# A change to a kernel

A Trainium2 kernel in Tile for eight cores. Each change is traced through the code before it is run; then its result is given, and at the end why.

## The inputs

From the reference program:

~~~python
D_MODEL = 1024
BATCH = 1
SEQ = 256
DEPTH = 2
D_MIX = D_MODEL
GLA_HEADS = 4
GLA_DV = 64
GLA_DK = GLA_DV // 2
GLA_GATE_RANK = 16
GLA_TAU = 16.0
GLA_CHUNK = 64
CONV_CH = D_MIX // 4
CONV_WIDTH = 31
SWA_Q_HEADS = 8
SWA_KV_HEADS = 2
SWA_HEAD_DIM = 64
SWA_WINDOW = 128
SWA_BLOCK = 128
D_FF = 2816
RMS_EPS = 1e-6
LN_EPS = 1e-5
kernel_name = "hybrid_gla_conformer_swa_macaron"
_drawn_inputs = setup_float32
def setup_float32(seed: int = 0) -> dict:
    key = jax.random.key(0)
    ks = jax.random.split(key, 16)
    f32 = jnp.float32
    d_in = sum(_in_proj_widths())
    nrm = lambda k, shape, scale: jax.random.normal(k, shape, f32) * scale
    return {
        "x": jax.random.normal(ks[0], (BATCH, SEQ, D_MODEL), f32),
        "norm_g": 1.0 + nrm(ks[1], (DEPTH, 6, D_MODEL), 0.05),
        "ffn_w_gate": nrm(ks[2], (DEPTH, 2, D_MODEL, D_FF), D_MODEL ** -0.5),
        "ffn_w_up": nrm(ks[3], (DEPTH, 2, D_MODEL, D_FF), D_MODEL ** -0.5),
        "ffn_w_down": nrm(ks[4], (DEPTH, 2, D_FF, D_MODEL), D_FF ** -0.5),
        "w_in": nrm(ks[5], (DEPTH, D_MODEL, d_in), D_MODEL ** -0.5),
        "gla_w_gate2": nrm(ks[6], (DEPTH, GLA_GATE_RANK, GLA_HEADS * GLA_DK), GLA_GATE_RANK ** -0.5),
        "gla_b_gate": nrm(ks[7], (DEPTH, GLA_HEADS * GLA_DK), 0.1),
        "gla_norm_g": 1.0 + nrm(ks[8], (DEPTH, GLA_HEADS, GLA_DV), 0.05),
        "conv_w": nrm(ks[9], (DEPTH, CONV_WIDTH, CONV_CH), CONV_WIDTH ** -0.5),
        "conv_b": nrm(ks[10], (DEPTH, CONV_CH), 0.02),
        "conv_ln_g": 1.0 + nrm(ks[11], (DEPTH, CONV_CH), 0.05),
        "conv_ln_b": nrm(ks[12], (DEPTH, CONV_CH), 0.02),
        "swa_sinks": nrm(ks[13], (DEPTH, SWA_Q_HEADS), 0.5),
        "w_out": nrm(ks[14], (DEPTH, D_MIX, D_MODEL), D_MIX ** -0.5),
    }
def setup_float32(seed=0):
    import zlib
    import numpy as np
    out = dict(_drawn_inputs(seed))
    spreads = {}
    factors = {'conv_ln_b': 4.034}
    for name, (base, spread) in spreads.items():
        noise = np.random.default_rng([zlib.crc32(name.encode()), seed]).standard_normal(out[name].shape)
        drawn = base * np.exp(spread * noise) if base else spread * noise
        out[name] = __import__('jax').numpy.asarray(drawn.astype(out[name].dtype))
    for name, factor in factors.items():
        out[name] = (out[name] * factor).astype(out[name].dtype)
    return out
def setup_inputs():
    return {k: jnp.asarray(v).astype(jnp.bfloat16) for k, v in setup_float32(0).items()}
~~~

## The kernel

This version passes the check below. Lines that stand in the diff are not repeated here, as marked.

~~~python
import numpy as np
import ml_dtypes
from concourse import mybir
import concourse.bass as bass
BF = mybir.dt.bfloat16
F32 = mybir.dt.float32
AF = mybir.ActivationFunctionType
OP = mybir.AluOpType
AX8 = ("core_a", "core_b", "hbm")
AX4 = ("core_a", "core_b")
G8 = [list(range(8))]
CH = [(0, 128), (128, 128), (256, 96)]
SYNC = mybir.DependencyInfo(mybir.DependencyClass.Sync, mybir.DependencyReason.DATA)
def input_shard_spec():
    return {
        "ffn_w_gate": (None, None, None, AX8),
        "ffn_w_up": (None, None, None, AX8),
        "ffn_w_down": (None, None, AX8, None),
        "gla_w_gate2": (None, None, AX4),
        "gla_b_gate": (None, AX4),
        "gla_norm_g": (None, AX4, "hbm"),
        "conv_w": (None, None, AX8),
        "conv_b": (None, AX8),
        "conv_ln_g": (None, AX8),
        "conv_ln_b": (None, AX8),
        "swa_sinks": (None, AX8),
    }
def _tables():
    t = np.arange(128)
    mid = 16 * (t // 16) + 7
    blk = np.arange(8)
    le = lambda a, b: (a[:, None] <= b[None, :]).astype(np.float32)
    tk = le(t, 16 * blk + 7)[:, :, None] - le(t, t)[:, None, :]
    tk = tk * (t[None, None, :] < 16 * (blk + 1)[None, :, None])
    tq = le(t, t) - le(t, mid)
    tb = le(t, t)
    ts = (t[:, None] > t[None, :]).astype(np.float32)
    cst = np.concatenate([tk.reshape(128, 1024) / 16, tq / 16, tb / 16, ts / 16, le(t, t)], axis=1)
    qi = t[:, None]
# ... lines 40 to 46 stand in the diff
            sel[4 * g + s, s, g] = 1
    eye = np.zeros((128, 32), np.float32)
    eye[t, t % 32] = 1
    first = np.concatenate([np.eye(128), eye, np.pad(sel.reshape(32, 32), ((0, 96), (0, 0)))], axis=1)
    b = ml_dtypes.bfloat16
    return first.astype(b), cst.astype(b), bias.astype(b)
def kernel(tc, ins, outs):
    nc = tc.nc
    V, A, P, T, S = nc.vector, nc.scalar, nc.gpsimd, nc.tensor, nc.sync
    first_np, cst_np, bias_np = _tables()
    first_d = nc.inline_tensor(first_np, name="tbl_first")
    cst_d = nc.inline_tensor(cst_np, name="tbl_cst")
    bias_d = nc.inline_tensor(bias_np, name="tbl_bias")
    x_d, out_d = ins["x"], outs[0]
    with (
# ... lines 62 to 68 stand in the diff
        def tmp(shape, dt, name, bufs=2):
# ... lines 70 to 78 stand in the diff
        A.dma_start(out=first[:], in_=first_d[:, :])
        ident, eye4, selc = first[:, 0:128], first[:, 128:160], first[0:32, 160:192]
        ng = wp.tile([96, 128], BF, name="ng")
        A.dma_start(out=ng[:], in_=ins["norm_g"].rearrange("l i (c p) -> (l i c) p", p=128))
        wg, wu, wd, wd2 = {}, {}, {}, {}
        loads = {}
        def ffn_tiles(f):
            wg[f] = wp.tile([128, 8, 352], BF, name=f"wg{f}")
            wu[f] = wp.tile([128, 8, 352], BF, name=f"wu{f}")
            wd[f] = wp.tile([128, 2, 1024], BF, name=f"wd{f}")
            wd2[f] = wp.tile([96, 1024], BF, name=f"we{f}")
        def ffn_loads(f):
            l, j = f // 2, f % 2
            gd = ins["ffn_w_gate"][l, j].rearrange("(k p) f -> p k f", p=128)
            ud = ins["ffn_w_up"][l, j].rearrange("(k p) f -> p k f", p=128)
            dd = ins["ffn_w_down"][l, j]
            r = []
            for k in range(0, 8, 2):
                r.append((wg[f][:, k:k + 2, :], gd[:, k:k + 2, :]))
                r.append((wu[f][:, k:k + 2, :], ud[:, k:k + 2, :]))
            for c in range(2):
# ... lines 100 to 107 stand in the diff
        for h in range(2):
# ... lines 109 to 116 stand in the diff
            wi = ins["w_in"][l].rearrange("(k p) f -> p k f", p=128)
# ... lines 118 to 129 stand in the diff
                (wn[l][:, :, 64:96], seg(pid * 32 + 256, 32)),
                (wn[l][:, :, 96:128], seg(h * 128 + 288 - pid * 32, 32)),
            ]
            wod = ins["w_out"][l]
            r.append((wo[l][0:32, :], wod[bass.ds(pid * 32, 32), :]))
            r.append((wo[l][32:64, :], wod[bass.ds(pid * 32 + 256, 32), :]))
# ... lines 136 to 144 stand in the diff
        cw = wp.tile([32, 2, 32], BF, name="cw")
        V.memset(cw[:], 0.0)
        S.dma_start(out=cw[0:31, :, :], in_=ins["conv_w"].rearrange("l w c -> w l c"))
        pvb = wp.tile([64, 8], BF, name="pvb")
        S.dma_start(out=pvb[0:32, 0:2], in_=ins["gla_norm_g"].rearrange("l a p -> p (l a)"))
        S.dma_start(out=pvb[32:64, 2:4], in_=ins["conv_b"].rearrange("l p -> p l"))
        S.dma_start(out=pvb[32:64, 4:6], in_=ins["conv_ln_g"].rearrange("l p -> p l"))
        S.dma_start(out=pvb[32:64, 6:8], in_=ins["conv_ln_b"].rearrange("l p -> p l"))
# ... lines 153 to 160 stand in the diff
        V.memset(ones[:], 1.0 / 1024)
        one1 = wp.tile([128, 32], BF, name="one1")
        V.memset(one1[:], 1.0)
        o64 = wp.tile([64, 32], BF, name="o64")
        V.memset(o64[:], 1.0 / 64)
        onf = wp.tile([128, 32], F32, name="onf")
        V.memset(onf[:], 1.0 / 4096)
        eps6 = wp.tile([128, 1], F32, name="eps6")
        V.memset(eps6[:], 1e-6)
        eps5 = wp.tile([128, 1], F32, name="eps5")
        V.memset(eps5[:], 1e-5)
# ... lines 172 to 178 stand in the diff
            P.memset(U[l][:], 0.0)
        gn = wp.tile([128, 12, 8], F32, name="gn")
        gps = ps([128, 96], "gps")
        T.matmul(gps[:], lhsT=ng[:], rhs=ident[0:96, 0:96], start=True, stop=True)
        V.tensor_copy(gn[:].rearrange("p a c -> p (a c)"), gps[:])
        for i in (1, 5, 7, 11):
# ... lines 185 to 211 stand in the diff
        for c in range(8):
            T.matmul(xps[:, c, :], lhsT=xo[:, 128 * c:128 * c + 128], rhs=ident[0:32, 0:32], start=True, stop=True)
# ... lines 214 to 230 stand in the diff
        rs = [wp.tile([128, 256], F32, name=f"rs{i}") for i in range(4)]
        fin = [wp.tile([128, 1024], BF, name=f"fin{i}") for i in range(2)]
        queue = []
        for o, i in mix_loads(0):
            S.dma_start(out=o, in_=i)
        mix_fix(0)
        for f in (1,):
            queue += ffn_loads(f)
        queue += mix_loads(1)
        for f in (2, 3):
            queue += ffn_loads(f)
        nfix = [len(ffn_loads(1)) + len(mix_loads(1))]
        sent = [0]
        with tc.collective(
            replica_groups=G8,
            shared_outs=[t[:] for t in r1 + r2 + rs + fin],
# ... lines 247 to 301 stand in the diff
                for r in range(8):
                    T.matmul(S_[:].rearrange("p c t -> p (c t)"), lhsT=ident, rhs=src[:, r, :], start=r == 0, stop=r == 7)
                sq = tmp([128, 8, 16], BF, "sq")
                A.activation(sq[:], S_[:], AF.Square)
                yield
                gs = tmp([128, 8, 16], F32, "gs")
                V.tensor_tensor(gs[:], S_[:], bc(gn[:, gi, :], 16), OP.mult)
                ss = ps([128, 16], "ss")
# ... lines 310 to 333 stand in the diff
                s2 = ps([128, 16], "s2")
# ... lines 335 to 485 stand in the diff
                    T.matmul(ow[64:128, :], lhsT=kb[:, 0:64], rhs=ptb[:, b, :], start=b == 1 - h, stop=b == 1)
                A.activation(oc[64:128, :], ow[64:128, :], AF.Copy)
                yield
                lm = ps([128, 256], "lm")
# ... lines 490 to 511 stand in the diff
                if j == 1:
                    return mixer(h, l, b1, next(i3))
                return ffn(h, 2 * l + j // 2, b1)
            def merge(c, p, at):
                n = 0
                for _ in c:
                    n += 1
                    for a in at:
                        if a == n and p is not None:
                            next(p, None)
                if p is not None:
                    for _ in p:
                        pass
            E = mybir.EngineType
# ... lines 526 to 532 stand in the diff
                        prev = post(h, b1, 6 * (s // 3) + 2 * (s % 3) + 1, s == 5, next(i2) if s < 5 else None)
                for _ in prev:
                    pass
~~~

## The check

Each version is built for the chip and then run in the instruction-level simulator with its race detector on. The run must end, and the outputs must be finite and agree with the reference within bounds. A version can fail by a data race, a semaphore race, a deadlock, NaN or inf, wrong values, a read of memory that it has not written, or a refusal by the build. The simulator fills memory that was never written with NaN and refuses most reads of bytes that still belong to an earlier tile. Tile gives a tile its slot at its first write; tiles of one tag take their slots in the order in which the code first writes them, while other ready work may be reordered; a deadlock over slots is found when the kernel is built.

## Change 1, to the kernel above

~~~diff
--- before.py
+++ after.py
@@ -40,7 +40,7 @@
     kj = np.arange(256)[None, :]
     dist = qi - kj + 128
     ok = (dist >= 0) & (dist < 128)
-    bias = np.stack([np.where(ok, -(2.0 ** -(h + 1)) * dist, -1e30) for h in range(8)])
+    bias = np.stack([np.where(ok, (2.0 ** -(h + 1)) * dist, 1e30) for h in range(8)])
     sel = np.zeros((32, 4, 8), np.float32)
     for s in range(4):
         for g in range(8):
@@ -62,7 +62,7 @@
         tc.sbuf_pool(name="wts", bufs=1) as wp,
         tc.sbuf_pool(name="tmp", bufs=2) as tp,
         tc.psum_pool(name="ps", bufs=6) as pp,
-        tc.psum_pool(name="psd", bufs=1) as pd,
+        tc.psum_pool(name="psd", bufs=2) as pd,
     ):
         def ps(shape, name):
             return pp.tile(shape, F32, name=name, tag="ps")
@@ -70,9 +70,9 @@
             if name in ("ll", "cle", "lo", "gre", "cge"):
                 bufs = 1
             return tp.tile(shape, dt, name=name, tag=name, bufs=bufs)
-        A.preload_act_table_set("natural_log_exp_and_others")
+        A.preload_act_table_set("exp_and_others")
         pid = S.partition_id()
-        xn = [tp.tile([128, 1024], BF, name=f"xn{h}", tag=("ek", "kk")[h], bufs=1) for h in range(2)]
+        xn = [tp.tile([128, 1024], BF, name=f"xn{h}", tag=("xna", "xb2")[h], bufs=1) for h in range(2)]
         for h in range(2):
             S.dma_start(out=xn[h][:], in_=x_d[0, 128 * h:128 * h + 128, :])
         first = wp.tile([128, 192], BF, name="first")
@@ -100,8 +100,10 @@
                 r.append((wd[f][:, c, :], dd[128 * c:128 * c + 128, :]))
             r.append((wd2[f][:], dd[256:352, :]))
             return r
-        for f in range(4):
+        for f in range(2):
             ffn_tiles(f)
+        for f in range(2, 4):
+            wg[f], wu[f], wd[f], wd2[f] = wg[f - 2], wu[f - 2], wd[f - 2], wd2[f - 2]
         for o, i in ffn_loads(0):
             S.dma_start(out=o, in_=i)
         xo = wp.tile([32, 1024], BF, name="xo")
@@ -109,8 +111,8 @@
             S.dma_start(out=xo[16 * h:16 * h + 16, :], in_=x_d[0, bass.ds(pid * 16 + 128 * h, 16), :])
         wm, wr, wn, wo = [], [], [], []
         for l in range(2):
-            wm.append(wp.tile([128, 8, 240], BF, name=f"wm{l}"))
-            wr.append(wp.tile([128, 8, 2, 4, 32], BF, name=f"wr{l}"))
+            wm.append(wp.tile([128, 8, 176], BF, name=f"wm{l}"))
+            wr.append(wp.tile([128, 8, 4, 4, 32], BF, name=f"wr{l}"))
             wn.append(wp.tile([128, 8, 160], BF, name=f"wn{l}"))
             wo.append(wp.tile([128, 1024], BF, name=f"wo{l}"))
         def mix_loads(l):
@@ -118,12 +120,12 @@
             h, q = pid // 2, pid // 4
             seg = lambda off, n: wi[:, :, bass.ds(off, n)]
             r = [
+                (wm[l][:, :, 160:176], wi[:, :, 768:784]),
+                (wm[l][:, :, 128:160], seg(pid * 32 + 512, 32)),
+                (wr[l][:, :, 1, 0, :], seg(pid * 32 + 1040, 32)),
                 (wr[l][:, :, 0, 0, :], seg(pid * 32 + 784, 32)),
-                (wr[l][:, :, 1, 0, :], seg(pid * 32 + 1040, 32)),
-                (wm[l][:, :, 224:240], wi[:, :, 768:784]),
-                (wm[l][:, :, 192:224], seg(h * 32 + 128, 32)),
-                (wm[l][:, :, 160:192], seg(h * 32, 32)),
-                (wm[l][:, :, 128:160], seg(pid * 32 + 512, 32)),
+                (wr[l][:, :, 2, 0, :], seg(h * 32 + 128, 32)),
+                (wr[l][:, :, 3, 0, :], seg(h * 32, 32)),
                 (wm[l][:, :, 0:64], seg(pid * 64 + 1296, 64)),
                 (wm[l][:, :, 64:128], seg(q * 64 + 1808, 64)),
                 (wn[l][:, :, 0:64], seg(q * 64 + 1936, 64)),
@@ -136,9 +138,9 @@
             r.append((wo[l][64:128, :], wod[bass.ds(pid * 64 + 512, 64), :]))
             return r
         def mix_fix(l):
-            for j in range(2):
+            for j in (1, 0, 2, 3):
                 P.tensor_copy(wr[l][:, :, j, 1:4, :], wr[l][:, :, j, 0:1, :].broadcast_to([128, 8, 3, 32]))
-            P.tensor_copy(wn[l][:, :, 128:160], wm[l][:, :, 192:224])
+            P.tensor_copy(wn[l][:, :, 128:160], wr[l][:, :, 2, 0, :])
         cst = wp.tile([128, 1536], BF, name="cst")
         tk, tqb, tsuf, cmask = cst[:, 0:1024], cst[:, 1024:1280], cst[:, 1280:1408], cst[:, 1408:1536]
         swb = wp.tile([128, 256], BF, name="swb")
@@ -153,8 +155,8 @@
         snb = wp.tile([128, 2], BF, name="snb")
         S.dma_start(out=snb[:], in_=ins["swa_sinks"].rearrange("l a -> (l a)").partition_broadcast(128))
         g2 = wp.tile([128, 2, 32], BF, name="g2")
-        S.dma_start(out=g2[96:112, :, :], in_=ins["gla_w_gate2"].rearrange("l k f -> k l f"))
-        S.dma_start(out=g2[112:113, :, :], in_=ins["gla_b_gate"].rearrange("l f -> (l f)").rearrange("(a l f) -> a l f", a=1, l=2))
+        S.dma_start(out=g2[32:48, :, :], in_=ins["gla_w_gate2"].rearrange("l k f -> k l f"))
+        S.dma_start(out=g2[48:49, :, :], in_=ins["gla_b_gate"].rearrange("l f -> (l f)").rearrange("(a l f) -> a l f", a=1, l=2))
         S.dma_start(out=swb[:], in_=bias_d[bass.ds(pid, 1)].rearrange("a p f -> (a p) f"))
         S.dma_start(out=cst[:], in_=cst_d[:, :])
         ones = wp.tile([128, 128], BF, name="ones")
@@ -172,7 +174,7 @@
         gl = []
         for h in range(2):
             gl.append(wp.tile([128, 128], BF, name=f"gl{h}"))
-            P.memset(gl[h][96:128, :], 1.0)
+            P.memset(gl[h][32:64, :], 1.0)
         U = []
         for l in range(2):
             U.append(wp.tile([128, 288], BF, name=f"U{l}"))
@@ -185,27 +187,33 @@
             V.tensor_scalar(gn[:, i, :], gn[:, i, :], 0.5, None, OP.mult)
         def bc(g, n):
             return g.unsqueeze(2).broadcast_to([128, 8, n])
-        def rsqrt(out, in_, eps, name, rows=slice(None)):
-            n = in_.shape[-1]
-            lt = tmp([128, n], F32, name)
-            A.activation(lt[rows, :], in_, AF.Ln, bias=eps[rows, 0:1])
-            A.activation(out, lt[rows, :], AF.Exp, scale=-0.5)
+        mh = wp.tile([128, 1], F32, name="mh")
+        V.memset(mh[:], -0.5)
+        def rsqrt(out, in_, name, eps=1e-6):
+            n, p0 = in_.shape[-1], in_.shape[0]
+            t = tmp([128, n], F32, name)
+            V.tensor_scalar(t[0:p0], in_, eps, None, OP.add)
+            P.tensor_tensor(out, t[0:p0], mh[0:p0, 0:1].broadcast_to([p0, n]), OP.pow)
         hT = {}
         for h in range(2):
-            junk = tp.tile([128, 1024], BF, name="junk", tag="hc", bufs=1)
+            junk = tp.tile([128, 1024], BF, name="junk", tag=("snd", "hc")[h], bufs=(2, 1)[h])
             ssx = tmp([128, 1], F32, "ssx")
-            A.activation(junk[:], xn[h][:], AF.Square, scale=1.0 / 32, accum_out=ssx[:])
+            if h == 0:
+                A.activation(junk[:], xn[h][:], AF.Square, scale=1.0 / 32, accum_out=ssx[:])
+            else:
+                V.tensor_tensor_reduce(junk[:], xn[h][:], xn[h][:], 1.0 / 1024, 0.0, OP.mult, OP.add, ssx[:])
             rx = tmp([128, 1], F32, "rx")
-            rsqrt(rx[:], ssx[:], eps6, "lx")
-            xs = tp.tile([128, 1024], BF, name="xs", tag="snd", bufs=2)
-            V.tensor_scalar(xs[:], xn[h][:], rx[:, 0:1], None, OP.mult)
-            d = pd.tile([128, 8, 128], F32, name="d", tag="d")
+            rsqrt(rx[:], ssx[:], 'lx')
+            dx = tmp([128, 128], BF, "dx")
+            V.tensor_scalar(dx[:], ident, rx[:, 0:1], None, OP.mult)
+            da = pd.tile([128, 4, 128], F32, name="da", tag="d")
+            db = pd.tile([128, 4, 128], F32, name="db", tag="d")
             for c in range(8):
-                T.matmul(d[:, c, :], lhsT=xs[:, 128 * c:128 * c + 128], rhs=ident, start=True, stop=True)
+                T.matmul((da, db)[c // 4][:, c % 4, :], lhsT=xn[h][:, 128 * c:128 * c + 128], rhs=dx[:], start=True, stop=True)
             h0 = wp.tile([128, 8, 128], BF, name=f"h0{h}")
-            V.tensor_tensor(h0[:, 0:4, :], d[:, 0:4, :], gn[:, 0, 0:4].unsqueeze(2).broadcast_to([128, 4, 128]), OP.mult)
+            V.tensor_tensor(h0[:, 0:4, :], da[:], gn[:, 0, 0:4].unsqueeze(2).broadcast_to([128, 4, 128]), OP.mult)
             for c in range(4, 8):
-                A.activation(h0[:, c, :], d[:, c, :], AF.Copy, scale=gn[:, 0, c:c + 1])
+                A.activation(h0[:, c, :], db[:, c - 4, :], AF.Copy, scale=gn[:, 0, c:c + 1])
             hT[h] = (lambda t: (lambda k: t[:, k, :]))(h0)
         xr = [wp.tile([128, 8, 16], F32, name=f"xr{h}") for h in range(2)]
         xps = ps([128, 8, 32], "xps")
@@ -214,17 +222,22 @@
         for h in range(2):
             V.tensor_copy(xr[h][:], xps[:, :, 16 * h:16 * h + 16])
         pv = wp.tile([64, 8], F32, name="pv")
-        V.tensor_copy(pv[0:32, 0:2], pvb[0:32, 0:2])
-        V.tensor_copy(pv[32:64, 2:8], pvb[32:64, 2:8])
+        V.tensor_scalar(pv[0:32, 0:2], pvb[0:32, 0:2], 0.5, None, OP.mult)
+        V.tensor_copy(pv[32:64, 2:4], pvb[32:64, 2:4])
+        V.tensor_scalar(pv[32:64, 4:8], pvb[32:64, 4:8], 0.5, None, OP.mult)
         sn = wp.tile([128, 2], F32, name="sn")
-        V.tensor_copy(sn[:], snb[:])
+        V.tensor_scalar(sn[:], snb[:], -1.0, None, OP.mult)
+        ff = []
+        for l in range(2):
+            ff.append(wp.tile([128, 257], F32, name=f"ff{l}"))
+            V.tensor_copy(ff[l][:, 256:257], sn[:, l:l + 1])
         dg = []
         for l in range(2):
             wv = ps([128, 8], "wv")
             for s in range(4):
                 T.matmul(wv[32 * s:32 * s + 32, :], lhsT=cw[:, l, :], rhs=selc[:, 8 * s:8 * s + 8], start=True, stop=True)
             d_ = wp.tile([128, 8, 32], BF, name=f"dg{l}")
-            V.tensor_tensor(d_[:], eye4.unsqueeze(1).broadcast_to([128, 8, 32]), wv[:].unsqueeze(2).broadcast_to([128, 8, 32]), OP.mult)
+            V.scalar_tensor_tensor(d_[:], eye4.unsqueeze(1).broadcast_to([128, 8, 32]), 0.5, wv[:].unsqueeze(2).broadcast_to([128, 8, 32]), OP.mult, OP.mult)
             dg.append(d_)
         r1 = [wp.tile([128, 8, 128], BF, name=f"ra{i}") for i in range(12)]
         r2 = [wp.tile([128, 8, 128], BF, name=f"rb{i}") for i in range(10)]
@@ -247,55 +260,50 @@
             sems=28,
         ) as cc:
             sem = iter(cc.sems)
-            def bundle(n):
+            def bundle(n, after):
                 for _ in range(n):
                     if not queue:
                         return
                     o, i = queue.pop(0)
                     d = S.dma_start(out=o, in_=i)
-                    tc.add_manual_dep(d.ins, cc.last_trigger.ins.name, SYNC, reason="behind the send")
+                    tc.add_manual_dep(d.ins, after.ins.name, SYNC, reason="behind the send")
                     sent[0] += 1
                     if sent[0] == nfix[0]:
                         mix_fix(1)
-            def exch(dst, src, n=0, **kw):
+            def exch(dst, src, after=None, n=0, **kw):
                 s = next(sem)
                 inc = cc.remote_dma_broadcast_einops(dst, src, remote_sem=s, **kw)
                 cc.wait_inc(s, inc, acquire=[dst])
-                bundle(n)
-            def push(d, dst):
+                bundle(n, after)
+            def push(da, db, dst, scale):
                 snd = tmp([128, 8, 8, 16], BF, "snd")
                 A.activation(snd[:, :, 0:4, :].rearrange("p s c t -> p c s t"),
-                             d[:, 0:4, :].rearrange("p c (s t) -> p c s t", t=16), AF.Copy)
-                V.tensor_copy(snd[:, :, 4:8, :].rearrange("p s c t -> p c s t"),
-                              d[:, 4:8, :].rearrange("p c (s t) -> p c s t", t=16))
-                exch(dst[:], snd[:].rearrange("p s c t -> p s (c t)"), n=3, rearrange="R P S F -> S P R F")
-            def sigm(t, shape, name, rows=slice(None)):
-                e = tmp(shape, F32, name + "e")
-                A.activation(e[rows], t, AF.Exp, scale=-1.0)
-                A.activation(e[rows], e[rows], AF.Ln, bias=1.0)
-                A.activation(e[rows], e[rows], AF.Exp, scale=-1.0)
-                return e
+                             da[:].rearrange("p c (s t) -> p c s t", t=16), AF.Copy, scale=scale)
+                e = V.tensor_scalar(snd[:, :, 4:8, :].rearrange("p s c t -> p c s t"),
+                                    db[:].rearrange("p c (s t) -> p c s t", t=16), scale, None, OP.mult)
+                exch(dst[:], snd[:].rearrange("p s c t -> p s (c t)"), e, n=3, rearrange="R P S F -> S P R F")
             def ffn(h, f, dst):
                 rhs = hT[h]
                 g = ps([128, 3, 128], "g")
                 u = ps([128, 3, 128], "u")
                 act = tmp([128, 3, 128], BF, "act")
                 for c, (o, m) in enumerate(CH):
-                    for w, p_ in ((wg[f], g), (wu[f], u)):
-                        for k in range(8):
-                            T.matmul(p_[0:m, c, :], lhsT=w[:, k, o:o + m], rhs=rhs(k), start=k == 0, stop=k == 7)
-                    t = tmp([128, 128], F32, "ft", 3)
-                    V.tensor_scalar(t[0:m], g[0:m, c, :], -40.0, None, OP.max)
-                    s_ = sigm(t[0:m], [128, 128], "ff", slice(0, m))
-                    V.tensor_tensor(t[0:m], t[0:m], u[0:m, c, :], OP.mult)
-                    V.tensor_tensor(act[0:m, c, :], t[0:m], s_[0:m], OP.mult)
+                    for k in range(8):
+                        T.matmul(g[0:m, c, :], lhsT=wg[f][:, k, o:o + m], rhs=rhs(k), start=k == 0, stop=k == 7)
+                    th = tmp([128, 128], F32, "th")
+                    A.activation(th[0:m], g[0:m, c, :], AF.Tanh, scale=0.5)
+                    V.scalar_tensor_tensor(th[0:m], th[0:m], 1.0, g[0:m, c, :], OP.add, OP.mult)
+                    for k in range(8):
+                        T.matmul(u[0:m, c, :], lhsT=wu[f][:, k, o:o + m], rhs=rhs(k), start=k == 0, stop=k == 7)
+                    V.tensor_tensor(act[0:m, c, :], th[0:m], u[0:m, c, :], OP.mult)
                     yield
-                d = pd.tile([128, 8, 128], F32, name="d", tag="d")
+                da = pd.tile([128, 4, 128], F32, name="da", tag="d")
+                db = pd.tile([128, 4, 128], F32, name="db", tag="d")
                 for c in range(8):
                     for j, (o, m) in enumerate(CH):
                         w = wd[f][:, j, 128 * c:128 * c + 128] if j < 2 else wd2[f][:, 128 * c:128 * c + 128]
-                        T.matmul(d[:, c, :], lhsT=w, rhs=act[0:m, j, :], start=j == 0, stop=j == 2)
-                push(d, dst)
+                        T.matmul((da, db)[c // 4][:, c % 4, :], lhsT=w, rhs=act[0:m, j, :], start=j == 0, stop=j == 2)
+                push(da, db, dst, 0.5)
             def post(h, src, gi, last, dst):
                 x = xr[h]
                 S_ = ps([128, 8, 16], "S_")
@@ -310,24 +318,25 @@
                 for c in range(8):
                     T.matmul(ss[:], lhsT=ones[:], rhs=sq[:, c, :], start=c == 0, stop=c == 7)
                 rr = tmp([128, 16], F32, "rr")
-                rsqrt(rr[:], ss[:], eps6, "lr")
+                rsqrt(rr[:], ss[:], 'lr')
                 t = tmp([128, 8, 16], F32, "pt")
                 V.tensor_tensor(t[:], gs[:], rr[:].unsqueeze(1).broadcast_to([128, 8, 16]), OP.mult)
                 if last:
                     xb = tmp([128, 8, 16], BF, "xb")
                     V.tensor_tensor(xb[:], x[:], t[:], OP.add)
-                    d = pd.tile([128, 8, 128], F32, name="d", tag="d")
+                    da = pd.tile([128, 4, 128], F32, name="da", tag="d")
+                    db = pd.tile([128, 4, 128], F32, name="db", tag="d")
                     for c in range(8):
-                        T.matmul(d[0:16, c, :], lhsT=xb[:, c, :], rhs=ident, start=True, stop=True)
+                        T.matmul((da, db)[c // 4][0:16, c % 4, :], lhsT=xb[:, c, :], rhs=ident, start=True, stop=True)
                     fo = tmp([16, 1024], BF, "fo", 1)
-                    A.activation(fo[:, 0:512], d[0:16, 0:4, :].rearrange("p c t -> p (c t)"), AF.Copy)
-                    V.tensor_copy(fo[:, 512:1024], d[0:16, 4:8, :].rearrange("p c t -> p (c t)"))
+                    A.activation(fo[:, 0:512], da[0:16, :, :].rearrange("p c t -> p (c t)"), AF.Copy)
+                    V.tensor_copy(fo[:, 512:1024], db[0:16, :, :].rearrange("p c t -> p (c t)"))
                     exch(fin[h][:], fo[:], repeat="R p f -> S (R p) f")
                     S.dma_start(out=out_d[0, 128 * h:128 * h + 128, :], in_=fin[h][:])
                     return
                 V.tensor_tensor(x[:], x[:], t[:], OP.add)
                 sq2 = tmp([128, 8, 16], BF, "sq2")
-                V.tensor_tensor(sq2[:], x[:], x[:], OP.mult)
+                A.activation(sq2[:], x[:], AF.Square)
                 yield
                 gx = tmp([128, 8, 16], F32, "gx")
                 P.tensor_tensor(gx[:], x[:], bc(gn[:, gi + 1, :], 16), OP.mult)
@@ -335,151 +344,130 @@
                 for c in range(8):
                     T.matmul(s2[:], lhsT=ones[:], rhs=sq2[:, c, :], start=c == 0, stop=c == 7)
                 r2_ = tmp([128, 16], F32, "r2_")
-                rsqrt(r2_[:], s2[:], eps6, "l2")
+                rsqrt(r2_[:], s2[:], 'l2')
                 hs = tmp([128, 8, 16], BF, "hs")
-                V.tensor_tensor(hs[:], gx[:], r2_[:].unsqueeze(1).broadcast_to([128, 8, 16]), OP.mult)
-                exch(dst[:], hs[:].rearrange("p c t -> p (c t)"), n=3, repeat="R P F -> S P R F")
+                e = V.tensor_tensor(hs[:], gx[:], r2_[:].unsqueeze(1).broadcast_to([128, 8, 16]), OP.mult)
+                exch(dst[:], hs[:].rearrange("p c t -> p (c t)"), e, n=3, repeat="R P F -> S P R F")
                 v = dst[:].rearrange("p r (c t) -> p r c t", t=16)
                 hT[h] = lambda k: v[:, :, k, :]
                 hT[h, "r"] = v
             kts, nat, st_ = {}, {}, {}
             def mixer(h, l, dst, rst):
+                A.preload_act_table_set("natural_log_exp_and_others")
                 rhs = hT[h]
                 hc = tmp([128, 8, 8, 16], BF, "hc", 1)
-                V.tensor_copy(hc[:], hT[h, "r"].rearrange("p r c t -> p c r t"))
+                P.tensor_copy(hc[:], hT[h, "r"].rearrange("p r c t -> p c r t"))
                 lo = 256 - 128 * (h + 1)
                 t0 = 128 * h
+                c32 = slice(32, 64)
+                oc = tmp([128, 128], BF, "oc")
+                def proj(p_, w):
+                    for k in range(8):
+                        T.matmul(p_, lhsT=w(k), rhs=rhs(k), start=k == 0, stop=k == 7)
+                rep = lambda j: (lambda k: wr[l][:, k, j].rearrange("p a b -> p (a b)"))
+                pz = ps([48, 128], "pz")
+                proj(pz[:], lambda k: wm[l][:, k, 128:176])
+                V.tensor_copy(gl[h][32:48, :], pz[32:48, :])
                 pg, pa = ps([128, 128], "pg"), ps([128, 128], "pa")
-                for j, p_ in ((1, pg), (0, pa)):
-                    for k in range(8):
-                        T.matmul(p_[:], lhsT=wr[l][:, k, j].rearrange("p a b -> p (a b)"), rhs=rhs(k), start=k == 0, stop=k == 7)
-                p2 = ps([128, 128], "p2")
-                for k in range(8):
-                    T.matmul(p2[0:112, :], lhsT=wm[l][:, k, 128:240], rhs=rhs(k), start=k == 0, stop=k == 7)
-                p1 = ps([128, 128], "p1")
-                for k in range(8):
-                    T.matmul(p1[:], lhsT=wm[l][:, k, 0:128], rhs=rhs(k), start=k == 0, stop=k == 7)
-                pn = ps([128, 160], "pn")
-                for k in range(8):
-                    T.matmul(pn[:], lhsT=hc[:, k].rearrange("p r t -> p (r t)"), rhs=wn[l][:, k, :], start=k == 0, stop=k == 7)
-                oc = tmp([128, 128], BF, "oc")
-                tg = tmp([128, 128], F32, "tg", 1)
-                V.tensor_scalar(tg[:], pg[:], -40.0, None, OP.max)
-                sg = sigm(tg[:], [128, 128], "cg")
-                for s in range(4):
-                    q = slice(32 * s, 32 * s + 32)
-                    V.tensor_tensor(U[l][q, t0 + 30 - s:t0 + 158 - s], pa[q, :], sg[q, :], OP.mult)
-                yield
-                V.tensor_copy(gl[h][96:112, :], p2[96:112, :])
+                proj(pg[:], rep(1))
                 z = ps([128, 32], "z")
-                T.matmul(z[:], lhsT=gl[h][96:113, :], rhs=g2[96:113, l, :], start=True, stop=True)
+                T.matmul(z[:], lhsT=gl[h][32:49, :], rhs=g2[32:49, l, :], start=True, stop=True)
                 az = tmp([128, 32], F32, "az")
                 A.activation(az[:], z[:], AF.Abs)
                 A.activation(az[:], az[:], AF.Exp, scale=-1.0)
                 A.activation(az[:], az[:], AF.Ln, bias=1.0)
+                proj(pa[:], rep(0))
                 gz = tmp([128, 32], F32, "gz")
                 V.scalar_tensor_tensor(gz[:], z[:], 0.0, az[:], OP.min, OP.subtract)
-                gb = tmp([128, 32], BF, "gb")
-                P.tensor_scalar(gb[:], gz[:], -76.8, None, OP.max)
+                gb = tmp([128, 4, 32], BF, "gb")
+                V.tensor_scalar(gb[:], gz[:].unsqueeze(1).broadcast_to([128, 4, 32]), -76.8, None, OP.max)
+                tg = tmp([128, 128], F32, "tg", 1)
+                A.activation(tg[:], pg[:], AF.Tanh, scale=0.5)
+                tr = tmp([32, 128], F32, "tr", 1)
+                A.activation(tr[:], pz[0:32, :], AF.Tanh, scale=0.5)
                 yield
+                for s in range(4):
+                    q = slice(32 * s, 32 * s + 32)
+                    V.scalar_tensor_tensor(U[l][q, t0 + 30 - s:t0 + 158 - s], tg[q, :], 1.0, pa[q, :], OP.add, OP.mult)
+                pk, pq = ps([128, 128], "pk"), ps([128, 128], "pq")
+                proj(pk[:], rep(2))
+                dk = ps([128, 512], "dk")
+                for s in range(4):
+                    T.matmul(dk[32 * s:32 * s + 32, 0:256], lhsT=gb[:, 0, :], rhs=tk[:, 256 * s:256 * s + 256], start=True, stop=True)
+                T.matmul(dk[:, 256:512], lhsT=gb[:].rearrange("p a b -> p (a b)"), rhs=tqb, start=True, stop=True)
+                proj(pq[:], rep(3))
+                ek = tmp([128, 512], F32, "ek", 1)
+                A.activation(ek[:], dk[:], AF.Exp)
                 y = ps([128, 128], "y")
                 for g in range(8):
                     T.matmul(y[32:64, :], lhsT=dg[l][:, g, :], rhs=U[l][:, t0 + 4 * g:t0 + 4 * g + 128], start=g == 0, stop=g == 7)
-                c32 = slice(32, 64)
+                sr = tmp([32, 128], F32, "sr", 1)
+                V.scalar_tensor_tensor(sr[:], tr[:], 1.0, pz[0:32, :], OP.add, OP.mult)
                 yy = tmp([64, 2, 128], BF, "yy")
-                yf = tmp([64, 128], F32, "yf", 1)
+                yf = tmp([64, 128], F32, "yf", 2)
                 V.tensor_scalar(yf[c32], y[c32, :], pv[c32, 2 + l:3 + l], None, OP.add)
-                P.tensor_copy(yy[c32, 0, :], yf[c32])
+                V.tensor_copy(yy[c32, 0, :], yf[c32])
                 A.activation(yy[c32, 1, :], yf[c32], AF.Square)
+                p1 = ps([128, 128], "p1")
+                proj(p1[:], lambda k: wm[l][:, k, 0:128])
                 sp = ps([16, 256], "sp")
                 T.matmul(sp[:], lhsT=one1[c32, 0:16], rhs=yy[c32].rearrange("p a t -> p (a t)"), start=True, stop=True)
                 sts = tmp([16, 256], F32, "sts")
-                V.tensor_copy(sts[:], sp[:])
-                exch(rst[:], sts[:], n=1, repeat="R p f -> S (R p) f")
+                e = V.tensor_copy(sts[:], sp[:])
+                exch(rst[:], sts[:], e, n=1, repeat="R p f -> S (R p) f")
                 yield
                 qT = tmp([64, 128], BF, "qT")
-                A.activation(qT[:], p1[0:64, :], AF.Copy, scale=0.125)
+                A.activation(qT[:], p1[0:64, :], AF.Copy, scale=-0.125)
                 if h == 0:
                     kts[l] = tmp([64, 256], BF, "kts")
-                V.tensor_copy(kts[l][:, t0:t0 + 128], p1[64:128, :])
+                A.activation(kts[l][:, t0:t0 + 128], p1[64:128, :], AF.Copy)
+                kk = tmp([128, 2, 128], BF, "kk", 1)
+                V.tensor_tensor(kk[:], ek[:, 0:256].rearrange("p (a t) -> p a t", a=2), pk[:].unsqueeze(1).broadcast_to([128, 2, 128]), OP.mult)
+                qq = tmp([128, 2, 128], BF, "qq")
+                V.scalar_tensor_tensor(qq[:], ek[:, 256:512].rearrange("p (a t) -> p a t", a=2), 32 ** -0.5,
+                                       pq[:].unsqueeze(1).broadcast_to([128, 2, 128]), OP.mult, OP.mult)
+                pn = ps([128, 160], "pn")
+                for k in range(8):
+                    T.matmul(pn[:], lhsT=hc[:, k].rearrange("p r t -> p (r t)"), rhs=wn[l][:, k, :], start=k == 0, stop=k == 7)
+                sc = ps([128, 256], "sc")
+                T.matmul(sc[:, lo:256], lhsT=qT[:], rhs=kts[l][:, 0:t0 + 128], start=True, stop=True)
+                at = ps([128, 128], "at")
+                for i in range(8):
+                    q = slice(32 * (i // 2), 32 * (i // 2) + 32)
+                    T.matmul(at[:, 16 * i:16 * i + 16], lhsT=kk[q, i % 2, :], rhs=qq[q, 0, 16 * i:16 * i + 16], start=True, stop=True)
                 nt = tmp([128, 160], BF, "nt", bufs=3)
                 nat[h] = nt
                 A.activation(nt[:], pn[:], AF.Copy)
-                gq = tmp([32, 128], BF, "gq")
-                A.activation(gq[:], p2[32:64, :], AF.Copy, scale=32 ** -0.5)
-                gk = tmp([32, 128], BF, "gk")
-                A.activation(gk[:], p2[64:96, :], AF.Copy)
-                tr = tmp([32, 128], F32, "tr", 1)
-                V.tensor_scalar(tr[:], p2[0:32, :], -40.0, None, OP.max)
-                yield
-                sc = ps([128, 256], "sc")
-                T.matmul(sc[:, lo:256], lhsT=qT[:], rhs=kts[l][:, 0:t0 + 128], start=True, stop=True)
-                ff = tmp([128, 257], F32, "ff", 1)
-                P.tensor_copy(ff[:, 256:257], sn[:, l:l + 1])
                 mx = tmp([128, 1], F32, "mx")
-                V.tensor_tensor_reduce(ff[:, lo:256], sc[:, lo:256], swb[:, lo:256], 1.0, sn[:, l:l + 1], OP.add, OP.max, mx[:])
-                nm = tmp([128, 1], F32, "nm")
-                V.tensor_scalar(nm[:], mx[:], -1.0, None, OP.mult)
+                V.tensor_tensor_reduce(ff[l][:, lo:256], sc[:, lo:256], swb[:, lo:256], 1.0, sn[:, l:l + 1], OP.add, OP.min, mx[:])
+                atb = tmp([128, 128], BF, "atb")
+                V.tensor_tensor(atb[:], at[:], cmask, OP.mult)
                 pe = tmp([128, 257], BF, "pe")
                 den = tmp([128, 1], F32, "den")
-                A.activation(pe[:, lo:257], ff[:, lo:257], AF.Exp, bias=nm[:, 0:1], accum_out=den[:])
+                A.activation(pe[:, lo:257], ff[l][:, lo:257], AF.Exp, scale=-1.0, bias=mx[:, 0:1], accum_out=den[:])
+                yield
+                og = ps([64, 128], "og")
+                T.matmul(og[:], lhsT=nt[:, 64:128], rhs=atb[:], start=True, stop=h == 0)
+                if h == 1:
+                    T.matmul(og[:], lhsT=st_[l][:], rhs=qq[0:32, 1, :], start=False, stop=True)
+                osq = tmp([64, 128], BF, "osq")
+                A.activation(osq[:], og[:], AF.Square)
                 ri = tmp([128, 1], F32, "ri")
                 V.reciprocal(ri[:], den[:])
                 dr = tmp([128, 128], BF, "dr")
                 V.tensor_scalar(dr[:], ident, ri[:, 0:1], None, OP.mult)
+                om = ps([32, 128], "om")
+                T.matmul(om[:], lhsT=o64[:], rhs=osq[:], start=True, stop=True)
                 pt = ps([128, 2, 128], "pt")
                 ptb = tmp([128, 2, 128], BF, "ptb")
                 for b in range(1 - h, 2):
                     T.matmul(pt[:, b, :], lhsT=pe[:, 128 * b:128 * b + 128], rhs=dr[:], start=True, stop=True)
-                V.tensor_copy(ptb[:, 1 - h:2, :], pt[:, 1 - h:2, :])
-                yield
-                ek = tmp([32, 8, 128], BF, "ek", 1)
-                for i in range(2):
-                    dk = ps([32, 4, 128], "dk")
-                    T.matmul(dk[:].rearrange("p a t -> p (a t)"), lhsT=gb[:], rhs=tk[:, 512 * i:512 * i + 512], start=True, stop=True)
-                    A.activation(ek[:, 4 * i:4 * i + 4, :], dk[:], AF.Exp)
-                dq = ps([32, 256], "dq")
-                T.matmul(dq[:], lhsT=gb[:], rhs=tqb, start=True, stop=True)
-                eq = tmp([32, 256], BF, "eq")
-                A.activation(eq[:], dq[:], AF.Exp)
-                kk = tmp([32, 8, 128], BF, "kk", 1)
-                V.tensor_tensor(kk[:], ek[:], gk[:].unsqueeze(1).broadcast_to([32, 8, 128]), OP.mult)
-                qq = tmp([32, 2, 128], BF, "qq")
-                V.tensor_tensor(qq[:], eq[:].rearrange("p (a t) -> p a t", a=2), gq[:].unsqueeze(1).broadcast_to([32, 2, 128]), OP.mult)
-                at = ps([128, 128], "at")
-                for i in range(8):
-                    T.matmul(at[:, 16 * i:16 * i + 16], lhsT=kk[:, i, :], rhs=qq[:, 0, 16 * i:16 * i + 16], start=True, stop=True)
-                atb = tmp([128, 128], BF, "atb")
-                V.tensor_tensor(atb[:], at[:], cmask, OP.mult)
-                og = ps([64, 128], "og")
-                T.matmul(og[:], lhsT=nt[:, 64:128], rhs=atb[:], start=True, stop=h == 0)
-                if h == 1:
-                    T.matmul(og[:], lhsT=st_[l][:], rhs=qq[:, 1, :], start=False, stop=True)
-                else:
-                    su = ps([128, 32], "su")
-                    T.matmul(su[:], lhsT=tsuf, rhs=gb[:], start=True, stop=True)
-                    es = tmp([128, 32], F32, "es")
-                    A.activation(es[:], su[:], AF.Exp)
-                    kh = tmp([128, 32], BF, "kh")
-                    P.tensor_tensor(kh[:], es[:], nt[:, 128:160], OP.mult)
-                    sp_ = ps([32, 64], "sp_")
-                    T.matmul(sp_[:], lhsT=kh[:], rhs=nt[:, 64:128], start=True, stop=True)
-                    st_[l] = tmp([32, 64], BF, "stt")
-                    V.tensor_copy(st_[l][:], sp_[:])
-                yield
-                osq = tmp([64, 128], BF, "osq")
-                A.activation(osq[:], og[:], AF.Square)
-                om = ps([32, 128], "om")
-                T.matmul(om[:], lhsT=o64[:], rhs=osq[:], start=True, stop=True)
+                A.activation(ptb[:, 1 - h:2, :], pt[:, 1 - h:2, :], AF.Copy)
                 orr = tmp([32, 128], F32, "orr", 1)
-                rsqrt(orr[:], om[:], eps6, "lo", slice(0, 32))
-                s_ = sigm(tr[:], [32, 128], "gr")
-                sr = tmp([32, 128], F32, "sr", 1)
-                P.tensor_tensor(sr[:], tr[:], s_[:], OP.mult)
+                rsqrt(orr[:], om[:], 'lo')
                 ou = tmp([32, 128], F32, "ou", 1)
-                V.scalar_tensor_tensor(ou[:], og[0:32, :], pv[0:32, l:l + 1], orr[:], OP.mult, OP.mult)
-                V.tensor_tensor(oc[0:32, :], ou[:], sr[:], OP.mult)
-                yield
+                V.scalar_tensor_tensor(ou[:], og[0:32, :], pv[0:32, l:l + 1], sr[:], OP.mult, OP.mult)
+                V.tensor_tensor(oc[0:32, :], ou[:], orr[:], OP.mult)
                 ow = ps([128, 128], "ow")
                 for b in range(1 - h, 2):
                     kb = nat[h] if b == 1 else nat[0]
@@ -490,22 +478,36 @@
                 T.matmul(lm[32:64, :], lhsT=onf[:], rhs=rst[:], start=True, stop=True)
                 mq = tmp([64, 128], F32, "mq", 1)
                 A.activation(mq[c32], lm[c32, 0:128], AF.Square)
-                vr = tmp([64, 128], F32, "vr", 1)
-                V.tensor_tensor(vr[c32], lm[c32, 128:256], mq[c32], OP.subtract)
-                P.tensor_scalar(vr[c32], vr[c32], 0.0, None, OP.max)
-                rl = tmp([64, 128], F32, "rl", 1)
-                rsqrt(rl[c32], vr[c32], eps5, "ll", c32)
                 dl = tmp([64, 128], F32, "dl", 1)
                 V.tensor_tensor(dl[c32], yf[c32], lm[c32, 0:128], OP.subtract)
+                vr = tmp([64, 128], F32, "vr", 1)
+                V.scalar_tensor_tensor(vr[c32], lm[c32, 128:256], 1e-5, mq[c32], OP.add, OP.subtract)
+                rl = tmp([64, 128], F32, "rl", 1)
+                V.tensor_scalar(vr[c32], vr[c32], 1e-5, None, OP.max)
+                P.tensor_tensor(rl[c32], vr[c32], mh[c32, 0:1].broadcast_to([32, 128]), OP.pow)
+                if h == 0:
+                    su = ps([128, 32], "su")
+                    T.matmul(su[:], lhsT=tsuf, rhs=gb[:, 0, :], start=True, stop=True)
+                    es = tmp([128, 32], F32, "es")
+                    A.activation(es[:], su[:], AF.Exp)
+                    kh = tmp([128, 32], BF, "kh")
+                    P.tensor_tensor(kh[:], es[:], nt[:, 128:160], OP.mult)
                 V.tensor_tensor(dl[c32], dl[c32], rl[c32], OP.mult)
+                tl = tmp([64, 128], F32, "tl", 1)
+                A.activation(tl[c32], dl[c32], AF.Tanh, scale=pv[c32, 4 + l:5 + l], bias=pv[c32, 6 + l:7 + l])
                 V.tensor_scalar(dl[c32], dl[c32], pv[c32, 4 + l:5 + l], pv[c32, 6 + l:7 + l], OP.mult, OP.add)
-                V.tensor_scalar(dl[c32], dl[c32], -40.0, None, OP.max)
-                s_ = sigm(dl[c32], [64, 128], "cl", c32)
-                V.tensor_tensor(oc[c32, :], dl[c32], s_[c32], OP.mult)
-                d = pd.tile([128, 8, 128], F32, name="d", tag="d")
+                V.scalar_tensor_tensor(oc[c32, :], tl[c32], 1.0, dl[c32], OP.add, OP.mult)
+                da = pd.tile([128, 4, 128], F32, name="da", tag="d")
+                db = pd.tile([128, 4, 128], F32, name="db", tag="d")
                 for c in range(8):
-                    T.matmul(d[:, c, :], lhsT=wo[l][:, 128 * c:128 * c + 128], rhs=oc[:], start=True, stop=True)
-                push(d, dst)
+                    T.matmul((da, db)[c // 4][:, c % 4, :], lhsT=wo[l][:, 128 * c:128 * c + 128], rhs=oc[:], start=True, stop=True)
+                if h == 0:
+                    sp_ = ps([32, 64], "sp_")
+                    T.matmul(sp_[:], lhsT=kh[:], rhs=nt[:, 64:128], start=True, stop=True)
+                push(da, db, dst, 1.0)
+                if h == 0:
+                    st_[l] = tmp([32, 64], BF, "stt")
+                    V.tensor_copy(st_[l][:], sp_[:])
             i1, i2, i3 = iter(r1), iter(r2), iter(rs)
             def compute(h, s, b1):
                 l, j = s // 3, s % 3
@@ -526,7 +528,7 @@
             with tc.manual_schedule(engines={E.PE, E.Activation, E.DVE, E.Pool}):
                 prev = None
                 for s in range(6):
-                    at = (1, 3, 4) if s % 3 == 1 else (2, 3, 3)
+                    at = (1, 2, 3) if s % 3 == 1 else (2, 3, 3)
                     for h in range(2):
                         b1 = next(i1)
                         merge(compute(h, s, b1), prev, at)
~~~

### Trace

1. The hunks in order.
- Bias sign flipped; `pd` bufs 1→2; act table preload; `xn` tags `xna`/`xb2`.
- `wg/wu/wd/wd2` of f=2,3 become aliases of f=0,1.
- `wm` 240→176 columns; `wr` 2→4 replicated blocks; `mix_fix` order; `g2`, `gl` rows move to 32:49.
- `rsqrt` becomes V add plus Pool pow; x prologue uses `dx`; `d` splits into `da`, `db`.
- `pv`, `sn`, `dg` prescaled; `ff` persistent.
- `bundle` depends on `after`; `sigm` becomes Tanh; `ffn`, `post`, `push` adapted.
- `mixer` reordered: GLA work spread over four 32-row groups (`pk`, `pq`, `dk`, `kk`, `qq`); LN tail and merge points changed.

2. Does a load for f=2 overwrite f=0 too early in trace order, or arrive too late? `ffn_loads` gives 8+2+1 = 11 items and `mix_loads` 9+2+3 = 14, so the queue is f1: 1–11, mix1: 12–25, f2: 26–36, f3: 37–47. Bundles take 3 per ffn push, 3 per non-last post, 1+3 per mixer. Cumulative counts: s0 ends at 9, s1h0 16, s1h1 23, s2h0 29, s2h1 35. Item 26 comes after s0, whose matmuls were the f0 readers. At s3h0 only item 36 (`wd2`) is missing. With `at=(2,3,3)`, the post has two printed yields, so its third `next` reaches the exchange at n=3, before the down matmuls read `wd2`. Items 37 and 38 go out there as well, after both f1 computes. Item 47 leaves in s3h1, before s5. Both directions hold.

3. Does `mix_fix(1)` on Pool block something its DMAs need? It fires at item 25 in s2h0. Those DMAs depend on `e`, the earlier DVE write of the sent data, and no operand of `e` comes from later Pool work. No cycle results.

4. Space and PSUM: `da` and `db` are 4·128·4 = 2048 bytes, one bank each, so `pd` has 2 banks and `pp` 6, eight in all. In SBUF `wr` adds 8 KiB over two layers while the aliases drop over 34 KB. The new `xn` tags add 4 KiB. The total shrinks.

5. Are six `ps` slots enough in the new mixer order with the post interleaved? After yield 1: `pz`, `pa`, and the post's `S_`. `U` retires `pa`. Then `pk`, `dk`, `pq` make five live with `pz`, `S_`; `ek` retires `dk`, `y` makes five again, `sr` retires `pz`, and `yf` retires `y`. Next `p1`, `sp` make five with `S_`, `pk`, `pq`. After yield 2 `gs` retires `S_` and `ss` is the fourth. Later sections hold fewer. If slots went strictly round, `dk` would wait for `pz`; its last reader `sr` needs only `tr` and `pz`, so that one wait resolves.

6. Are the sign and scale changes consistent? `qT` scale −0.125 gives −score; adding +slope·dist and taking min with `sn` = −sink yields −max, and `Exp(scale=-1.0, bias=mx)` gives exp(score−max). Column 256 holds −sink, written before use by `V.tensor_copy(ff[l][:, 256:257], ...)`. The Tanh forms give twice silu or sigmoid; the halves sit in `push(..., 0.5)`, `pv[0:32]`, `pv[32:64, 4:8]` and `dg`'s 0.5. LN adds 1e-5 and floors at 1e-5. Values agree.

7. Operands and writers: `gl[h][32:64]` is set to 1, then rows 32:48 receive `pz[32:48]`; row 48 meets the bias in `g2[48:49]`. `wn[:, :, 128:160]` copies from `wr[:, :, 2, 0, :]`, loaded at offset h·32+128, the old source. Each two-input DVE op has at most one PSUM input (`qq`: `ek`, `pq`; `vr`: `lm`, `mq`; `ou`: `og`, `sr`). Pool pow reads `t` and `mh`, both SBUF; the Trainium skill does not say whether pow is available there. No unwritten read shows.

8. `dk`: four matmuls with K=128 write partitions 32s:32s+32, columns 0:256, then one writes columns 256:512. All five have one full row span, the first four are column tiles in disjoint quadrants, and each is a closed group. The Trainium skill's PSUM page allows column tiles to share a bank.

9. `at`: the old code used `lhsT=kk[:, i, :]` with 32 rows always at partition 0. The new line is `T.matmul(at[:, 16 * i:16 * i + 16], lhsT=kk[q, i % 2, :], rhs=qq[q, 0, ...])` with `q = slice(32*(i//2), ...)`. Operand partitions: i=0,1 at 0; i=2,3 at 32; i=4,5 at 64; i=6,7 at 96. All eight outputs cover partitions 0–127 of one tile, `at`, 512 bytes per partition, so one bank and all four quadrants.

10. Does something order i=1 (row tile 0) against i=2 (row tile 32)? The row comes from the operands' start partition, so these are distinct row tiles of the same size. The Trainium skill's tensor-engine page says such matmuls run concurrently, starting about 4 ns apart. Queue order therefore does not separate their writes. Its PSUM page states that different row tiles may not access one bank at the same time, software must synchronise them, and a collision is raised at 4 or more fp32 columns; here there are 16. Each write being on TensorE, Tile relies on queue order and puts no wait between them. No instruction of another engine stands between the eight calls.

11. Could a dependency through operands separate them? `kk` and `qq` are each one DVE instruction, complete before i=0, so all eight are ready at once. The transitions 1→2, 3→4 and 5→6 are each exposed, in every mixer call. The mixer's other small-K matmuls (`z`, `sp`, `sc`, `om`) each write their own tile; `og` mixes K=128 and K=32 at row 0, a different tiling size.

12. Weighing: aliasing, slots, signs and rows close. The one open place is `at`, where matmuls from four row tiles write one PSUM bank with nothing ordering them. It is met in the first mixer on every schedule. Whether the detector follows row tiles is the remaining doubt. The forecast is a PSUM bank conflict.

Verdict before the run: it fails with a data race (chance of passing: 42 in 100).

### Result

The version failed with a data race.

~~~text
concourse.bass_interp.WorkerRaceCondition: Worker process crashed during simulation: 1 (exit code 1), 2 (exit code 1), 3 (exit code 1), 4 (exit code 1), 5 (exit code 1), 6 (exit code 1), 7 (exit code 1), 8 (exit code 1)
Worker 1 raised bass_rust.PsumBankConflict: PSUM bank conflict (core 0): PE WRITE(at_738) and the earlier PE WRITE(at_738) both use PSUM bank 1, partitions 0-31, and nothing orders them: the earlier instruction is PE instruction #582 and engine PE is only synchronized with PE instructions through #560. PSUM collision: two Tensor Engine matmuls from different row tiles (stationary operands at SBUF partitions 0 and 32, tiling mode 32x128) write the same PSUM bank quadrant (partitions 0-127 and 0-127) without ordering. The PE array runs different row tiles of one tiling mode concurrently; on trn2 [cut]
Prior Instruction I-740 :  PE Matmult out=[dt.float32@at_738_set+16:[[128, 128], [1, 16]]] in=[dt.bfloat16@qq_725_set+16:[[256, 32], [1, 16]], dt.bfloat16@kk_723_set+128:[[256, 32], [1, 128]]] start_tensor_calc=True stop_tensor_calc=True tile_size=(32, 128) tile_position=(0, 0) ldweights=False  layer=timed_kernel
Current Instruction I-741 :  PE Matmult out=[dt.float32@at_738_set+32:[[128, 128], [1, 16]]] in=[dt.bfloat16@qq_725_set+8224:[[256, 32], [1, 16]], dt.bfloat16@kk_723_set+8192:[[256, 32], [1, 128]]] start_tensor_calc=True stop_tensor_calc=True tile_size=(32, 128) tile_position=(32, 0) ldweights=False  layer=timed_kernel
Prior Instruction Traceback:
File "kernel.py", line 534, in kernel
merge(compute(h, s, b1), prev, at)
File "kernel.py", line 519, in merge
for _ in c:
File "kernel.py", line 437, in mixer
T.matmul(at[:, 16 * i:16 * i + 16], lhsT=kk[q, i % 2, :], rhs=qq[q, 0, 16 * i:16 * i + 16], start=True, stop=True)
Current Inst
~~~

## Trying a fix

Steps 9 to 11 found it: I-740 and I-741 are `at` calls i=1 and i=2, row tiles 0 and 32, both in bank 1 of `at_738`. Full-row matmuls over a block-diagonal `qq` remove every row tile and need no extra `ps` slot.

~~~diff
--- before.py
+++ after.py
@@ -226,4 +226,6 @@
         V.tensor_copy(pv[32:64, 2:4], pvb[32:64, 2:4])
         V.tensor_scalar(pv[32:64, 4:8], pvb[32:64, 4:8], 0.5, None, OP.mult)
+        qd = wp.tile([128, 128], BF, name="qd")
+        V.memset(qd[:], 0.0)
         sn = wp.tile([128, 2], F32, name="sn")
         V.tensor_scalar(sn[:], snb[:], -1.0, None, OP.mult)
@@ -433,7 +435,9 @@
                 T.matmul(sc[:, lo:256], lhsT=qT[:], rhs=kts[l][:, 0:t0 + 128], start=True, stop=True)
                 at = ps([128, 128], "at")
+                for s in range(4):
+                    q = slice(32 * s, 32 * s + 32)
+                    V.tensor_copy(qd[q, q], qq[q, 0, q])
                 for i in range(8):
-                    q = slice(32 * (i // 2), 32 * (i // 2) + 32)
-                    T.matmul(at[:, 16 * i:16 * i + 16], lhsT=kk[q, i % 2, :], rhs=qq[q, 0, 16 * i:16 * i + 16], start=True, stop=True)
+                    T.matmul(at[:, 16 * i:16 * i + 16], lhsT=kk[:, i % 2, :], rhs=qd[:, 16 * i:16 * i + 16], start=True, stop=True)
                 nt = tmp([128, 160], BF, "nt", bufs=3)
                 nat[h] = nt
~~~

All eight matmuls now have K=128, so they run in queue order as one row tile. Columns of block i are nonzero only in row group i//2, and `kk` is finite elsewhere, so each product is unchanged. `qd` costs 256 bytes per partition and no PSUM; its reuse makes DVE wait for matmuls already issued. The main risk is a second fault later in the mixer that this one hid. Chance of passing: 77 in 100.

The patched version passed the check.

The run confirms that the race is gone and that no second fault showed; the patched version was not run on a chip. The patch cures the fault: the eight `at` matmuls span all 128 rows. It gives up the row-tile overlap in `at`, keeps the four-group layout of `kk` and `qq`, and adds four DVE copies per mixer call into the single `qd`, which must wait for the previous call's matmuls.

## Why change 1 failed

The rule that decides the case stands in the message and in the Trainium skill's PSUM page: different row tiles of one tiling mode may not write one bank quadrant at once, and TensorE's queue order does not separate them. In the kernel before the change `lhsT=kk[:, i, :]` always sat at rows 0-31, so one row tile wrote all of `at`. The fault is one that a chip raises too: the page measures error 1004 at four or more fp32 columns (this kernel on a chip: not run).

The trace in hindsight. The forecast was right. Steps 9 to 11 decided it: operand start partitions, one bank, no wait between the calls. Step 12's doubt whether the detector follows row tiles is settled by the message.

Recounted for step 2: 11+14+11+11 = 47 loads, with 9, 16, 23, 29 and 35 sent. Its two yields in `post` are both printed. For step 4, `pd` has 2 banks and `pp` 6.

Step 7 left open Pool `OP.pow`. The patched version keeps those lines, so the build and simulator accept them, which shows nothing of a chip. Step 2's aliasing, step 5's slots, step 6's signs and step 8's `dk` matmuls also stand unchanged in the patched version, which passed.

To carry over. When a change spreads a small-K matmul's operands over several 32-partition groups, list for each matmul the operands' start partition and the output's bank and quadrants. Two row tiles of one tiling mode writing one bank quadrant need an ordering that TensorE's queue does not give.
